# A change to a kernel

A Trainium2 kernel in raw Bass. Each change is traced through the code before it is run; then its result is given, and at the end why.

## The inputs

From the reference program:

~~~python
D_MODEL = 1024
BATCH = 1
SEQ = 512
DEPTH = 1
DEC_BATCH = 8
DEC_SEQ = 8
PAST_LEN = 4096
PAGE_SIZE = 128
M_HEADS = 4
M_DK = D_MODEL // 8
M_DV = D_MODEL // M_HEADS
G_HEADS = 4
G_DK = D_MODEL // 8
G_DV = D_MODEL // G_HEADS
G_RANK = 16
G_TAU = 16.0
D_FF = 2688
CONV_W = 3
PLE_DIM = 256
CHUNK = 64
EPS = 1e-6
MQK_W = M_HEADS * M_DK
MV_W = M_HEADS * M_DV
GK_W = G_HEADS * G_DK
GV_W = G_HEADS * G_DV
IN_SIZES = [MQK_W, MQK_W, MV_W, M_HEADS, M_HEADS, MV_W,
            GK_W, GK_W, GV_W, G_RANK, GV_W,
            D_MODEL, D_MODEL]
N_IN = sum(IN_SIZES)
SPLIT_IDX = [int(v) for v in np.cumsum(IN_SIZES)[:-1]]
kernel_name = "mlstm_gla_gated_hybrid_step"
_drawn_inputs = setup_inputs
def setup_inputs(seed: int = 0) -> dict:
    key = jax.random.key(seed)
    ks = iter(jax.random.split(key, 40))
    def nrm(shape, scale):
        return jax.random.normal(next(ks), shape, jnp.float32) * scale
    def gain(shape):
        return 1.0 + nrm(shape, 0.05)
    d = {}
    d['x_prompt'] = nrm((BATCH, SEQ, D_MODEL), 1.0)
    d['x_sample'] = nrm((DEC_BATCH, DEC_SEQ, D_MODEL), 1.0)
    d['state_mlstm_C'] = nrm((DEPTH, DEC_BATCH, M_HEADS, M_DK, M_DV), 0.05)
    d['state_mlstm_n'] = nrm((DEPTH, DEC_BATCH, M_HEADS, M_DK), 0.5)
    d['state_mlstm_m'] = nrm((DEPTH, DEC_BATCH, M_HEADS), 1.0)
    d['state_gla_S'] = nrm((DEPTH, DEC_BATCH, G_HEADS, G_DK, G_DV), 0.1)
    d['state_ffn_conv'] = nrm((DEPTH, DEC_BATCH, CONV_W - 1, D_FF), 1.0)
    d['p_prompt'] = nrm((DEPTH, BATCH, SEQ, PLE_DIM), 1.0)
    d['p_sample'] = nrm((DEPTH, DEC_BATCH, DEC_SEQ, PLE_DIM), 1.0)
    d['norm_mix_g'] = gain((DEPTH, D_MODEL))
    d['w_in'] = nrm((DEPTH, D_MODEL, N_IN), D_MODEL ** -0.5)
    d['b_mi'] = nrm((DEPTH, M_HEADS), 0.1)
    d['b_mf'] = jnp.linspace(3.0, 6.0, M_HEADS, dtype=jnp.float32)[None, :] + nrm((DEPTH, M_HEADS), 0.1)
    d['g_mnorm'] = gain((DEPTH, MV_W))
    d['w_lr2'] = nrm((DEPTH, G_RANK, GK_W), G_RANK ** -0.5)
    d['b_lr2'] = nrm((DEPTH, GK_W), 0.1)
    d['g_gnorm'] = gain((DEPTH, GV_W))
    d['w_pa'] = nrm((DEPTH, MV_W, D_MODEL), MV_W ** -0.5)
    d['w_pb'] = nrm((DEPTH, GV_W, D_MODEL), GV_W ** -0.5)
    d['w_o'] = nrm((DEPTH, D_MODEL, D_MODEL), 0.5 * D_MODEL ** -0.5)
    d['norm_ffn_g'] = gain((DEPTH, D_MODEL))
    d['w_up'] = nrm((DEPTH, D_MODEL, 2 * D_FF), D_MODEL ** -0.5)
    d['conv_w'] = nrm((DEPTH, CONV_W, D_FF), CONV_W ** -0.5)
    d['conv_b'] = nrm((DEPTH, D_FF), 0.02)
    d['w_down'] = nrm((DEPTH, D_FF, D_MODEL), 0.5 * D_FF ** -0.5)
    d['norm_ple_g'] = gain((DEPTH, D_MODEL))
    d['w_ple_gate'] = nrm((DEPTH, D_MODEL, D_MODEL), D_MODEL ** -0.5)
    d['w_ple_proj'] = nrm((DEPTH, PLE_DIM, D_MODEL), 0.5 * PLE_DIM ** -0.5)
    d['final_norm_g'] = gain((D_MODEL,))
    return d
def setup_inputs(seed=0):
    import zlib
    import numpy as np
    out = dict(_drawn_inputs(seed))
    spreads = {}
    factors = {'g_mnorm': 7.476, 'g_gnorm': 6.989, 'conv_b': 8.0, 'norm_ple_g': 133.857}
    for name, (base, spread) in spreads.items():
        noise = np.random.default_rng([zlib.crc32(name.encode()), seed]).standard_normal(out[name].shape)
        drawn = base * np.exp(spread * noise) if base else spread * noise
        out[name] = __import__('jax').numpy.asarray(drawn.astype(out[name].dtype))
    for name, factor in factors.items():
        out[name] = (out[name] * factor).astype(out[name].dtype)
    return out
~~~

## The kernel

This version passes the check below. Parts that the changes do not touch are left out, as marked.

~~~python
from contextlib import ExitStack
import numpy as np
import concourse.bass as bass
from concourse import mybir
F32 = mybir.dt.float32
F32R = mybir.dt.float32r
I8 = mybir.dt.int8
ALU = mybir.AluOpType
ACT = mybir.ActivationFunctionType
P = 128
D = 1024
KT = D // P
TP, NB, LS = 512, 8, 8
TS = NB * LS
T = TP + TS
HALF = T // 2
EARLY = 6
H = 4
DK, DV = 128, 256
L = 128
NC = TP // L
FF = 2688
FT = FF // P
PLE = 256
PK = PLE // P
RANK = 16
TAU = 16.0
EPS = 1e-6
NY_POOL = 3
NGT = 4
WARM_PRODUCTS = 15
IDLE_PRODUCTS = 7
V_BY_VECTOR = {"mv": (1, 3), "gv": (0, 1, 3)}
UW = 2048
NORM_MIX, NORM_M, NORM_G, NORM_FFN, NORM_PLE, NORM_OUT = range(6)
PROMPT_LEVELS = [64, 32, 16, 8, 4, 2, 1]
SAMPLE_LEVELS = [4, 2, 1]
ZMO, ZGG, ZGA, ZGB = 0, 8, 16, 24
def chunk_span(c):
    return (c * L, L) if c < NC else (TP, TS)
# ... lines 41 to 47 left out
    at = {x: n for n, x in enumerate(units)}
    sched = [("norm_in",)]
    def lo(u):
        if u >= 1 and u + 1 < len(units) and units[u + 1] != ("pgate", 4):
            sched.append(("lo", u + 1))
    def unit(kind, i, after=None, before=()):
# ... lines 54 to 70 left out
    def units_of(kind, n, after):
        for i in range(n):
            unit(kind, i, {0: after.get(2 * i, ()), 1: after.get(2 * i + 1, ())})
# ... lines 74 to 86 left out
    def lpre(c, g):
        return [("lsub", c, g), ("lmul", c, g)]
    def gpre(c):
        return [("gpre", c), ("lsub", c, 0), ("gmul", c), ("lmul", c, 0)]
# ... lines 91 to 134 left out
MID = {("mq", 1, 0): {4: ("rspread", 0)},
       ("up", 0, 0): {KT - 1: ("rsum", 1)}, ("up", 0, 1): {4: ("rspread", 1)},
       ("pgate", 0, 0): {KT: ("rspread", 2)}}
SPANS = [(2 * L, T), (0, 2 * L)]
X_PIECES = [(0, 1), (1, 2), (2, 4), (4, 6), (6, 8)]
SECOND_HALF = {1: 1, 3: 2, 5: 3, 13: 5}
PLE_ORDER = [(0, n) for n in range(KT)] + [(1, (n + 4) % KT) for n in range(KT)]
def chunks_of(n):
    return {3: (2, 3, 4), 4: (0, 1)}.get(n, tuple(range(NC + 1)))
def levels_of(c, g):
    return (PROMPT_LEVELS if c < NC else SAMPLE_LEVELS)[2 * g:2 * g + 2]
def tiles_of(kind, i):
    if kind in ("mv", "gv"):
        return [(kind, (i, c)) for c in range(NC + 1)]
    if kind == "up":
        return [("gate", i), ("val", i)]
    if kind == "down":
        return [("down", i // 2)] if i % 2 else []
    if kind == "pproj":
        return [("pproj", n) for n in range(KT)]
    if kind == "pgate":
        return [("pgate", g) for g in {0: (0, 1), 1: (2, 3), 2: (4, 5, 8, 9), 3: (6, 7, 10, 11),
                                       4: (12, 13), 5: (14, 15)}[i]]
    return [(kind, 2 * i), (kind, 2 * i + 1)]
# ... lines 159 to 174 left out
def build(nc, ins, outs):
# ... lines 176 to 194 left out
    zs = nc.dram_tensor("gate_scratch", [32, P, T], F32).ap()
    hs = nc.dram_tensor("residual_scratch", [KT, P, T], F32).ap()
    with ExitStack() as ctx:
        base = 16512
        where = [base]
        def at(name, shape, dt, offset):
            return nc.alloc_sbuf_tensor_at(name, shape, dt, offset=offset)
        def put(name, shape, dt=F32):
            n = int(np.prod(shape[1:])) * (1 if dt == I8 else 4)
            t = at(name, shape, dt, where[0])
            where[0] += (n + 31) // 32 * 32
            return t
# ... lines 207 to 209 left out
        NMASK = where[0]
# ... lines 211 to 223 left out
        CONVST = where[0]
        convst = put("convst", [P, FT, NB, 2])
        stat = put("stat", [P, 3, NC + 1])
        wraw = put("wraw", [P, 2, UW])
        whi = put("whi", [P, 2, UW], F32R)
        wlo = put("wlo", [P, 2, UW], F32R)
        X = where[0]
        fm = [P, KT, T]
        ahi = at("ahi", fm, F32R, X)
        alo = at("alo", fm, F32R, X + 18432)
        VM = X + 36864
        vm = at("vm", [P, NC + 1, H, DV + 1], F32, VM)
        xT = at("xT", fm, F32, VM)
        VG = VM + 20576
        vg = at("vg", [P, NC + 1, H, DV], F32, VG)
        cst = at("cst", [P, 2, H, DV + 1], F32, VG)
# ... lines 240 to 245 left out
        QM = VG + 20480
# ... lines 247 to 249 left out
        stg = at("stg", [P, 2, T], F32, QM + 9216)
# ... lines 251 to 258 left out
        QG = QM + 18432
# ... lines 260 to 266 left out
        ST = QG + 18432
# ... lines 268 to 278 left out
        QB = G0 + 8192
# ... lines 280 to 285 left out
        MK = QB + 6400 + 1056
# ... lines 287 to 291 left out
        SM = MK + 6912
# ... lines 293 to 300 left out
        both = [(at("both0", [P, 4, P], F32R, VG + 18432), 0), (at("both1", [P, 2, P], F32R, SM + 992), 4),
                (at("both2", [P, 2, P], F32R, CONVST), 6)]
# ... lines 303 to 306 left out
        gt = at("gt", [P, NGT, T], F32, QG + 9216)
        sgt = at("sgt", [P, T], F32, MK)
        bt_t = at("bt_t", [P, 1, T], F32, MK + 2304)
        merged = at("merged", fm, F32, VM)
        mghi = at("mghi", fm, F32R, VG)
        mglo = at("mglo", fm, F32R, QM)
        xr = at("xr", [P, 2, T], F32, VM)
        hst = at("hst", [P, 2, T], F32, VM + 4608)
        achi = at("achi", [P, FT, T], F32R, X + 36864)
        aclo = at("aclo", [P, FT, T], F32R, X + 36864 + FT * T * 4)
        FS = X + 36864 + 2 * FT * T * 4
        GW = 2 + TP + NB * (2 + LS)
        gbuf = at("gbuf", [P, GW], F32, FS)
        cv = at("cv", [P, GW], F32, FS + 2400)
        sg = at("sg", [P, GW], F32, FS + 4800)
        vrs = at("vrs", [P, T], F32, FS + 7200)
        af = at("af", [P, T], F32, FS + 9504)
        acc = at("acc", [P, T], F32, FS + 11808)
        sq2 = at("sq2", [P, T], F32, FS + 14112)
        rsv = at("rsv", [P, T], F32, FS + 16416)
        convout = at("convout", [P, FT, 2 + 2 * NB], F32, FS + 18720)
        sqp = [sq2, af]
        h2 = at("h2", fm, F32, X)
        h3 = at("h3", fm, F32, X + 18432)
        ehi = at("ehi", fm, F32R, X + 36864)
        elo = at("elo", fm, F32R, X + 36864 + 18432)
        pj = at("pj", fm, F32, X + 36864 * 2)
        praw = at("praw", [P, PK, T], F32, X + 18432)
# ... lines 335 to 338 left out
        ps = ctx.enter_context(nc.psum_tensor("ps", [P, 2, 2, 512], F32))
        aux = ctx.enter_context(nc.psum_tensor("aux", [P, 4, 512], F32))
        def sem(name):
            return ctx.enter_context(nc.semaphore(name))
        def sems(name, n):
            return [sem(f"{name}{i}") for i in range(n)]
# ... lines 345 to 354 left out
        split_lo = sem("split_lo")
        half_done = sem("half_done")
        tile_ready = sem("tile_ready")
        tile_free = sems("tile_free", 2)
# ... lines 359 to 366 left out
        dve_step = sem("dve_step")
# ... lines 368 to 434 left out
        xr_in = sems("xr_in", 2)
        h_pre = sem("h_pre")
        c_hi = sem("c_hi")
        c_lo = sem("c_lo")
        hs_out = sems("hs_out", 2)
        ff_g = sem("ff_g")
        ff_cv = sem("ff_cv")
        ff_sg = sem("ff_sg")
        ff_pre = sem("ff_pre")
        ff_hi = sem("ff_hi")
        ff_lo = sem("ff_lo")
        h2_in = sem("h2_in")
        h2_new = sem("h2_new")
# ... lines 448 to 462 left out
        block = ctx.enter_context(nc.Block())
        def two(ap):
            return ap.rearrange("p (a b) -> p a b", a=2)
        def tile(t):
            return ps[:, t % 2, :, 0:HALF]
        def bcast(ap, n, where_):
            shape = list(ap.shape)
            return ap.unsqueeze(where_).broadcast_to(shape[:where_] + [n] + shape[where_:])
        def f32(ap):
            return ap.bitcast(F32)
        def pair_no(which, p):
            return 2 * (which == "g") + p
        ST_LOADED = [16, 80, 96, 160]
        def hm_of(x, k):
            return x[k // 4][:, k % 4, :]
        def both_of(k):
            x, k0 = both[0 if k < 4 else 1 if k < 6 else 2]
            return x[:, k - k0, :]
        def half_of(e):
            return slice(TS * e, TS * (e + 1))
# ... lines 483 to 493 left out
        def m1_no(c):
            return (c + 1) % (NC + 1)
        def pair_of(which):
            return (qt_s, ktok_s, att_s, kh_s, v2_s) if which == "m" else (qt, ktok, att, kh, v2)
        def xl_buffer(c, g, n):
            return (xl01[:, 0], xl01[:, 1], xl2[:, 0], xl3[:, 0])[2 * (g % 2) + n]
# ... lines 500 to 544 left out
        NCONST = 11 * 16
        def raw_count(u):
            return 16 * (u // 2 + 1)
        def width(u):
            kind, i = units[u]
            if kind == "down":
                return 11 * P if i % 2 == 0 else 10 * P
            return UW
        def used(eng, u):
            kind, i = units[u]
            if kind == "down" and i % 2 == 0:
                eng.wait_ge(half_done, i // 2 + 1)
            else:
                eng.wait_ge(tile_ready, tiles_until[u])
        @block.gpsimd
        def _(pool):
            pool.wait_ge(rs_ready, 5)
            lo, hi = SPANS[1]
            for k, (_, n) in enumerate(PLE_ORDER[KT:KT + NY_POOL]):
                pool.wait_ge(y_pre, k + 1)
                nc.gpsimd.tensor_tensor(yt[:, n, lo:hi], yt[:, n, lo:hi], rsv[:, lo:hi], ALU.mult)\
                    .then_inc(yp_ready, 1)
        @block.tensor
        def _(pe):
            def bank(j):
                if use_of[j] > 1:
                    pe.wait_ge(aux_free[bank_of[j]], use_of[j] - 1)
                return aux[:, bank_of[j], :]
            def slot(t):
                if t >= 2:
                    pe.wait_ge(tile_free[t % 2], t // 2)
# ... lines 576 to 607 left out
            def rows_of(x):
                return lambda k: x[:, k, :]
            def mid_stage(s):
                (rsum if s[0] == "rsum" else rspread)(s[1])
            def product(t, blocks, hi, lo, s, start=True, stop=True, ready=None, mid={}, low_part=None):
                for n, (col, k) in enumerate(blocks):
                    if n in mid:
                        mid_stage(mid[n])
                    if ready:
                        for q, before in ready:
                            pe.wait_ge(q, before + k + 1)
                    first, last = start and n == 0, stop and n == len(blocks) - 1
                    wh, wl = whi[:, s, col:col + P], wlo[:, s, col:col + P]
                    for x, w, f, e in ((hi, wh, first, False), (lo, wh, False, False), (hi, wl, False, last)):
                        if w is wl and low_part:
                            continue
                        for a in range(2):
                            mm = nc.tensor.matmul(ps[:, t % 2, a, 0:HALF], w, x(k)[:, a * HALF:(a + 1) * HALF],
                                                  start=f, stop=e)
                if low_part:
                    pe.wait_ge(split_lo, low_part)
                    for n, (col, k) in enumerate(blocks):
                        for a in range(2):
                            mm = nc.tensor.matmul(ps[:, t % 2, a, 0:HALF], wlo[:, s, col:col + P],
                                                  hi(k)[:, a * HALF:(a + 1) * HALF],
                                                  start=False, stop=n == len(blocks) - 1)
                if stop:
                    mm.then_inc(tile_ready, 1)
                if len(blocks) in mid:
                    mid_stage(mid[len(blocks)])
                return mm
            def span_product(t, place, s, low_part, ready=None, mid={}):
                (lo, hi), m = SPANS[place[0]], place[1] % 2
                out = ps[:, t % 2, 0, 0:hi - lo]
                if low_part is None:
                    for k in range(KT):
                        for q, before in ready or ():
                            pe.wait_ge(q, before + k + 1)
                        col = (2 * k + m) * P
                        wh, wl = whi[:, s, col:col + P], wlo[:, s, col:col + P]
                        for x, w, f, e in ((ehi, wh, k == 0, False), (elo, wh, False, False),
                                           (ehi, wl, False, k == KT - 1)):
                            mm = nc.tensor.matmul(out, w, x[:, k, lo:hi], start=f, stop=e)
                else:
                    for k in range(KT):
                        col = (2 * k + m) * P
                        nc.tensor.matmul(out, whi[:, s, col:col + P], ehi[:, k, lo:hi], start=k == 0, stop=False)
                        nc.tensor.matmul(out, whi[:, s, col:col + P], elo[:, k, lo:hi], start=False, stop=False)
                    pe.wait_ge(split_lo, low_part)
                    for k in range(KT):
                        col = (2 * k + m) * P
                        mm = nc.tensor.matmul(out, wlo[:, s, col:col + P], ehi[:, k, lo:hi],
                                              start=False, stop=k == KT - 1)
                mm.then_inc(tile_ready, 1)
                if KT in mid:
                    mid_stage(mid[KT])
            def first_unit(t):
                for k in range(KT):
# ... lines 666 to 681 left out
                    for n in range(2):
# ... lines 683 to 687 left out
                        if k == KT - 1:
                            mm.then_inc(tile_ready, 1)
            pe.wait_ge(ones_set, 1)
            for _ in range(WARM_PRODUCTS):
                nc.tensor.matmul(ps[:, 1, 1, 0:P], ones[:, :], ones[:, :], start=True, stop=True)
            counts = {"lv": 0}
            for s in sched:
                j, t = job_at[s], tile_at.get(s)
                if s[0] == "unit":
                    u = s[1]
                    kind, i = units[u]
                    if u:
                        pe.wait_ge(split_hi, u + 1)
                    if kind == "down":
                        pe.wait_ge(split_lo, u + 1)
                    if kind == "down" and i % 2 == 0:
                        slot(t)
                        product(t, [(b * P, b) for b in range(11)], rows_of(achi), rows_of(aclo), u % 2, stop=False,
                                ready=((ff_hi, 0), (ff_lo, 0)) if i == 0 else None).then_inc(half_done, 1)
                elif s[0] == "tile":
                    u, n = s[1:]
                    kind, i = units[u]
                    w = u % 2
                    mid = MID.get((kind, i, n), {})
# ... lines 712 to 716 left out
                    elif kind in ("mv", "gv"):
# ... lines 718 to 729 left out
                        if n == 0:
                            pe.wait_ge(split_lo, u + 1)
                        for k in range(KT):
                            for x in passes[1]:
                                mm = nc.tensor.matmul(out, x[:, k] if x is not None else both_of(k), wlo[:, w, k * DV:(k + 1) * DV],
                                                      start=False, stop=k == KT - 1)
                        mm.then_inc(tile_ready, 1)
                    elif kind == "down":
                        product(t, [(b * P, 11 + b) for b in range(10)], rows_of(achi), rows_of(aclo), w, start=False,
                                ready=((ff_hi, 0), (ff_lo, 0)) if i == 1 else None)
                    elif kind == "pproj":
                        pe.wait_ge(p_hi, PK)
                        pe.wait_ge(p_lo, PK)
                        product(t, [(k * D + n * P, k) for k in range(PK)], rows_of(phi), rows_of(plo), w,
                                low_part=u + 1 if n == 0 else None)
                    elif kind == "pgate":
                        low = u + 1 if n == 0 and i > 0 else None
                        if i == 0 and n == 0:
                            pe.wait_ge(split_lo, u + 1)
                        span_product(t, PLE_ORDER[tiles_of(kind, i)[n][1]], w, low, ((e_hi, 0), (e_lo, 0)) if (i, n) == (0, 0) else None, mid)
                    else:
                        hi, lo, ready = {
                            "pa": (lambda k: hm_of(hmhi, k), lambda k: hm_of(hmlo, k), ((bt_hi, 0), (bt_lo, 0))),
                            "pb": (rows_of(ahi), rows_of(alo), ((bt_hi, KT), (bt_lo, KT))),
                            "wo": (rows_of(mghi), rows_of(mglo), ((mg_hi, 0), (mg_lo, 0))),
                            "up": (rows_of(ahi), rows_of(alo), ((c_hi, 0), (c_lo, 0))),
                        }.get(kind, (rows_of(ahi), rows_of(alo), None))
                        if kind in ("pa", "pb") and i == 0:
                            first = [(k * 2 * P + n * P, k) for k in range(EARLY)]
                            pe.wait_ge(split_lo, u + 1)
                            product(t, first, hi, lo, w, stop=False, ready=ready)
                            for n2 in range(2) if n == 1 else ():
# ... lines 762 to 766 left out
                        if ready:
                            pe.wait_ge(split_lo, u + 1)
                        product(t, [(k * 2 * P + n * P, k) for k in range(KT)], hi, lo, w, ready=ready, mid=mid,
                                low_part=u + 1 if n == 0 and not ready else None)
# ... lines 771 to 947 left out
        def _(dve):
            V = nc.vector
            n_step = [0]
            def link(ins):
                n_step[0] += 1
                ins.then_inc(dve_step, 1)
                dve.wait_ge(dve_step, n_step[0])
            def job(j):
                dve.wait_ge(aux_ready, j + 1)
                return aux[:, bank_of[j], :]
            def free(ins, j):
                ins.then_inc(aux_free[bank_of[j]], 1)
# ... lines 960 to 963 left out
            V.memset(rscol[:, :], 1.0)
            link(V.memset(rowc[:, :, :], 0.0))
            V.memset(reset[:, 0:TP:L], 0.0)
            V.memset(reset[:, TP:T:LS], 0.0).then_inc(init_done, 1)
            dve.wait_ge(init_done, 1)
            lv = 0
            ng = {"gt": 0, "stg": 0, "tn": 0, "vs": 0}
            def lo_part(u):
                s, n = u % 2, width(u)
                dve.wait_ge(split_hi, u + 1)
                V.tensor_tensor(wlo[:, s, 0:n], wraw[:, s, 0:n], f32(whi[:, s, 0:n]), ALU.subtract)\
                    .then_inc(split_lo, 1)
            def lo_half(u, half):
                s, n = u % 2, width(u) // 2
                cols = slice(half * n, (half + 1) * n)
                dve.wait_ge(split_hi, u + 1)
                i = V.tensor_tensor(wlo[:, s, cols], wraw[:, s, cols], f32(whi[:, s, cols]), ALU.subtract)
                if half == 1:
                    i.then_inc(split_lo, 1)
            def rsum(n, j):
                ms, y, t = stat[:, 0, :], rscol[:, :] if n == 0 else stat[:, 1, :], stat[:, 2, :]
# ... lines 985 to 1011 left out
            def rspread(n, j):
# ... lines 1013 to 1024 left out
                dve.sem_inc(rs_ready, 1)
            def split_lo_of(dst, src, hi, done):
                V.tensor_tensor(dst, src, f32(hi), ALU.subtract).then_inc(done, 1)
            def add_square(n, x):
                if n == 0:
                    link(V.tensor_tensor(acc[:, :], x, x, ALU.mult))
                else:
                    link(V.tensor_tensor(sq2[:, :], x, x, ALU.mult))
                    i = V.tensor_tensor(acc[:, :], acc[:, :], sq2[:, :], ALU.add)
                    if n == KT - 1:
                        i.then_inc(sq_sum, 1)
                    else:
                        link(i)
            def evac(kind, i, t):
                dve.wait_ge(tile_ready, t + 1)
                full, fr = tile(t), tile_free[t % 2]
                if kind in ("mq", "mk", "gq", "gk"):
                    dst = {"mq": mq, "mk": mk, "gq": gq, "gk": gk}[kind][:, i, :]
                    c = DK ** -0.5 if kind in ("mk", "gq") else 1.0
                    ins_ = V.scalar_tensor_tensor(two(dst), full, c, two(rs[:, :]), ALU.mult, ALU.mult)
                    ins_.then_inc(fr, 1)
                    dve.wait_ge(fr, t // 2 + 1)
                    dve.sem_inc(fm_ready, 1)
                elif kind in ("mo", "gg", "ga", "gb"):
                    k = ng["stg"]
                    ng["stg"] += 1
                    if k >= 2:
                        dve.wait_ge(stg_out[k % 2], 16 * (k // 2))
                    V.tensor_tensor(two(stg[:, k % 2, :]), full, two(rs[:, :]), ALU.mult).then_inc(fr, 1)
                elif kind == "pa":
                    g = gt_take()
                    V.tensor_tensor(two(merged[:, i, :]), full, two(gt[:, g % NGT, :]), ALU.mult).then_inc(fr, 1)
                    dve.wait_ge(fr, t // 2 + 1)
                    dve.sem_inc(gt_used, 1)
                elif kind == "pb":
# ... lines 1060 to 1062 left out
                    g = gt_take()
                    V.tensor_tensor(two(gt[:, g % NGT, :]), full, two(gt[:, g % NGT, :]), ALU.mult).then_inc(fr, 1)
                    dve.wait_ge(fr, t // 2 + 1)
                    link(V.tensor_tensor(merged[:, i, :], merged[:, i, :], gt[:, g % NGT, :], ALU.add))
                    dve.sem_inc(gt_used, 1)
# ... lines 1068 to 1070 left out
                elif kind == "wo":
# ... lines 1072 to 1074 left out
                    x = hst[:, i % 2, :]
                    V.tensor_tensor(two(x), full, two(xr[:, i % 2, :]), ALU.add).then_inc(fr, 1)
                    dve.wait_ge(fr, t // 2 + 1)
                    dve.sem_inc(h_pre, 1)
                    add_square(i, x)
                    dve.wait_ge(c_hi, i + 1)
                    V.scalar_tensor_tensor(alo[:, i, :], x, gains[:, NORM_FFN, i:i + 1], f32(ahi[:, i, :]),
                                           ALU.mult, ALU.subtract).then_inc(c_lo, 1)
                elif kind == "gate":
                    if i >= 1:
                        dve.wait_ge(ff_g, 2 * i)
                    p0, p1 = ps[:, t % 2, 0, :], ps[:, t % 2, 1, :]
                    n1 = TP - HALF
                    tail = gbuf[:, 2 + TP:].rearrange("p (b s) -> p b s", s=2 + LS)
                    if i == 0:
                        dve.wait_ge(convst_in, 16)
                        V.memset(gbuf[:, 0:2], 0.0)
                    V.tensor_copy(tail[:, :, 0:2], convst[:, i, :, :])
                    V.tensor_tensor(gbuf[:, 2:2 + HALF], p0[:, 0:HALF], rsv[:, 0:HALF], ALU.mult)
                    V.tensor_tensor(gbuf[:, 2 + HALF:2 + TP], p1[:, 0:n1], rsv[:, HALF:TP], ALU.mult)
                    V.tensor_tensor(tail[:, :, 2:], p1[:, n1:HALF].rearrange("p (b s) -> p b s", s=LS),
                                    rsv[:, TP:].rearrange("p (b s) -> p b s", s=LS), ALU.mult).then_inc(fr, 1)
                    dve.wait_ge(fr, t // 2 + 1)
                    dve.sem_inc(ff_g, 1)
                    n = GW - 2
                    c = cv[:, 2:]
                    link(V.tensor_scalar(c, gbuf[:, 2:], convw[:, 2, i:i + 1], convb[:, i:i + 1], ALU.mult, ALU.add))
                    link(V.scalar_tensor_tensor(c, gbuf[:, 1:1 + n], convw[:, 1, i:i + 1], c, ALU.mult, ALU.add))
                    V.scalar_tensor_tensor(c, gbuf[:, 0:n], convw[:, 0, i:i + 1], c, ALU.mult, ALU.add)\
                        .then_inc(ff_cv, 1)
                elif kind == "val":
                    V.tensor_tensor(two(vrs[:, :]), full, two(rsv[:, :]), ALU.mult).then_inc(fr, 1)
                    dve.wait_ge(ff_sg, i + 1)
                    link(V.tensor_tensor(cv[:, 2:], cv[:, 2:], sg[:, 2:], ALU.mult))
                    dve.wait_ge(fr, t // 2 + 1)
                    tail = cv[:, 2 + TP:].rearrange("p (b s) -> p b s", s=2 + LS)
                    V.tensor_tensor(af[:, 0:TP], cv[:, 2:2 + TP], vrs[:, 0:TP], ALU.mult)
                    V.tensor_tensor(af[:, TP:].rearrange("p (b s) -> p b s", s=LS), tail[:, :, 2:],
                                    vrs[:, TP:].rearrange("p (b s) -> p b s", s=LS), ALU.mult).then_inc(ff_pre, 1)
                    dve.wait_ge(ff_hi, i + 1)
                    split_lo_of(aclo[:, i, :], af[:, :], achi[:, i, :], ff_lo)
                    dve.wait_ge(ff_lo, i + 1)
                elif kind == "down":
                    if i == 0:
                        dve.wait_ge(p_hi, PK)
                        V.tensor_tensor(plo[:, :, :], praw[:, :, :], f32(phi[:, :, :]), ALU.subtract)\
                            .then_inc(p_lo, PK)
                        dve.wait_ge(h2_in, 16)
                    x = h2[:, i, :]
                    V.tensor_tensor(two(x), full, two(x), ALU.add).then_inc(fr, 1)
                    dve.wait_ge(fr, t // 2 + 1)
                    dve.sem_inc(h2_new, 1)
                    add_square(i, x)
                elif kind == "pproj":
                    if i < KT // 2:
                        V.tensor_copy(two(pj[:, i, :]), full).then_inc(fr, 1)
                    dve.wait_ge(e_hi, i + 1)
                    V.scalar_tensor_tensor(elo[:, i, :], h2[:, i, :], gains[:, NORM_PLE, i:i + 1],
                                           f32(ehi[:, i, :]), ALU.mult, ALU.subtract).then_inc(e_lo, 1)
                elif kind == "pgate":
# ... lines 1135 to 1137 left out
                    V.tensor_tensor(sgp[:, g % 2, 0:hi - lo], ps[:, t % 2, 0, 0:hi - lo], rsv[:, lo:hi], ALU.mult)\
                        .then_inc(fr, 1)
                    dve.wait_ge(fr, t // 2 + 1)
                    dve.sem_inc(pg_pre, 1)
                    if g in SECOND_HALF:
# ... lines 1143 to 1153 left out
            def merge_ple(g):
                n, (lo, hi) = PLE_ORDER[g][1], SPANS[g // KT]
                x = sgp[:, g % 2, 0:hi - lo]
                if g == 0:
                    dve.wait_ge(pj_ready, KT // 2)
                dve.wait_ge(pg_sig, g + 1)
                link(V.tensor_tensor(x, x, pj[:, n, lo:hi], ALU.mult))
                V.tensor_tensor(h3[:, n, lo:hi], x, h2[:, n, lo:hi], ALU.add).then_inc(h3_new, 1)
# ... lines 1162 to 1174 left out
            def yout(n):
                lo, hi = SPANS[0]
                V.scalar_tensor_tensor(yt[:, n, lo:hi], h3[:, n, lo:hi], gains[:, NORM_OUT, n:n + 1],
                                       rsv[:, lo:hi], ALU.mult, ALU.mult).then_inc(y_ready, 1)
            def gt_take():
                k = ng["gt"]
                ng["gt"] += 1
                dve.wait_ge(gt_sig, k + 1)
                return k
            def tnorm(which, c):
# ... lines 1185 to 1188 left out
                S = [nsm[:, k, 0:hn] for k in range(6)]
# ... lines 1190 to 1207 left out
            def tnorm_apply(which, c):
# ... lines 1209 to 1211 left out
                S = [nsm[:, k, 0:hn] for k in range(6)]
# ... lines 1213 to 1227 left out
            for s in sched:
# ... lines 1229 to 1323 left out
                elif s[0] == "rows" and s[1] == 0:
                    dve.wait_ge(const_in, NCONST)
                    dve.wait_ge(misc_rows, 48)
                    R = [x[:, :] for x in rowt]
# ... lines 1328 to 1358 left out
                    def spread(dst, row, k):
                        for lo, hi, n, w, c0 in ((0, TP, NC, L, 0), (TP, T, NB, LS, NC)):
                            V.tensor_tensor(dst[:, lo:hi].rearrange("p (c s) -> p c s", s=w),
                                            row[:, lo:hi].rearrange("p (c s) -> p c s", s=w),
                                            bcast(rowc[:, k, c0:c0 + n], w, 2), ALU.add)
# ... lines 1364 to 1524 left out
                        def late(x):
                            return x.rearrange("p h (b s) -> p h b s", s=2 * w)[:, :, :, w:]
# ... lines 1527 to 1637 left out
        def _(act):
            A = nc.scalar
            n_step = [0]
            def link(ins):
                n_step[0] += 1
                ins.then_inc(act_step, 1)
                act.wait_ge(act_step, n_step[0])
            def hi_part(u):
                s, n = u % 2, width(u)
                act.wait_ge(raw_in[s], raw_count(u))
                if u >= 2:
                    used(act, u - 2)
                A.activation(whi[:, s, 0:n], wraw[:, s, 0:n], ACT.Copy).then_inc(split_hi, 1)
            def root(src, dst, done):
                A.activation(dst, src, ACT.Sqrt).then_inc(done, 1)
            gate_use = []
            for s in sched:
                if s[0] == "bt":
                    gate_use.append(((ZMO if s[1] == "m" else ZGG) + s[2], s[1] == "g"))
                elif s[0] == "tile" and units[s[1]][0] in ("pa", "pb"):
                    kind, i = tiles_of(*units[s[1]])[s[2]]
                    gate_use.append(((ZGA if kind == "pa" else ZGB) + i, False))
            ng = {"gt": 0, "gl": 0, "stg": 0, "tn": 0, "lv": 0}
            def gate_load():
                k = ng["gl"]
                if k >= len(gate_use):
                    return
                ng["gl"] += 1
                if k >= NGT:
                    act.wait_ge(gt_used, k - NGT + 1)
                z = gate_use[k][0]
                act.wait_ge(stg_out[z % 2], 16 * (z // 2 + 1))
                act.dma_start(gt[:, k % NGT, :], zs[z, :, :]).then_inc(gt_in[k % NGT], 16)
            def gate_sigmoid():
                k = ng["gt"]
                ng["gt"] += 1
                act.wait_ge(gt_in[k % NGT], 16 * (k // NGT + 1))
                silu = gate_use[k][1]
                if silu:
                    m = sum(x[1] for x in gate_use[:k])
                    if m:
                        act.wait_ge(silu_used, m)
                A.activation(sgt[:, :] if silu else gt[:, k % NGT, :], gt[:, k % NGT, :], ACT.Sigmoid).then_inc(gt_sig, 1)
            def square(g):
                n, (lo, hi) = PLE_ORDER[g][1], SPANS[g // KT]
# ... lines 1683 to 1693 left out
            def state_load(q):
                if q == 2:
                    for k in range(4):
                        act.wait_ge(st_out[0][k], 16 * 2)
                    act.wait_ge(cp_out, 32)
                src = ins["C_in"] if q < 2 else ins["S_in"]
                for e in range(2):
                    act.dma_start(st[e][:, :, 0:DV], src[2 * (q % 2) + e, :, :, :]).then_inc(st_in[e], 16)
            def state_reload(q, i):
                src = ins["C_in"] if q < 2 else ins["S_in"]
                for e in range(2):
                    act.wait_ge(st_out[e][i], 16 * q)
                    act.dma_start(st[e][:, i:NB:4, 0:DV], src[2 * (q % 2) + e, :, i:NB:4, :]).then_inc(st_in[e], 16)
            def copy_out(j, dst, src_p, wd):
                act.wait_ge(aux_ready, j + 1)
                i = A.activation(dst, aux[0:src_p, bank_of[j], 0:wd], ACT.Copy)
                i.then_inc(aux_free[bank_of[j]], 1)
                act.wait_ge(aux_free[bank_of[j]], use_of[j])
                act.sem_inc(h_out, 1)
# ... lines 1713 to 1718 left out
            for s in sched:
                j, t = job_at[s], tile_at.get(s)
                if s[0] == "norm_in":
                    for n, (k0, k1) in enumerate(X_PIECES):
                        act.wait_ge(x_in[n], 16)
                        for k in range(k0, k1):
                            A.activation(ahi[:, k, :], xT[:, k, :], ACT.Copy, scale=gains[:, NORM_MIX, k:k + 1])\
                                .then_inc(a_hi, 1)
                            if k == 0:
                                act.wait_ge(raw_first, 16)
                                A.activation(whi[:, 0, 0:UW // 2], wraw[:, 0, 0:UW // 2], ACT.Copy).then_inc(hi_first, 1)
                            elif k == 3:
                                act.wait_ge(raw_in[0], 16)
                                A.activation(whi[:, 0, UW // 2:], wraw[:, 0, UW // 2:], ACT.Copy).then_inc(split_hi, 1)
                    for k in range(KT):
                        if k >= 2:
# ... lines 1735 to 1741 left out
                        hi_part(u + 1)
                elif s[0] == "split":
                    hi_part(s[1])
                elif s[0] == "tile":
                    kind, i = tiles_of(*units[s[1]])[s[2]]
                    tt = t
                    if kind in ("mv", "gv"):
                        h, c = i
                        if c in V_BY_VECTOR[kind]:
                            continue
                        t0, ln = chunk_span(c)
                        if kind == "mv" and h == 0 and c == 0:
                            act.wait_ge(a_lo, KT)
# ... lines 1755 to 1761 left out
                        if kind == "mv" and h == 0 and c == 2:
                            state_load(0)
                        act.wait_ge(tile_ready, tt + 1)
                        if c == NC:
                            if h:
# ... lines 1767 to 1771 left out
                        A.activation(dst, ps[:, tt % 2, 0, 0:DV], ACT.Copy, scale=rscol[:, c:c + 1])\
                            .then_inc(tile_free[tt % 2], 1)
                        act.wait_ge(tile_free[tt % 2], tt // 2 + 1)
                        act.sem_inc(v_ready, 1)
# ... lines 1776 to 1967 left out
def pack(w, width):
    k, n = w.shape
    v = w.reshape(k // P, P, n // width, width).transpose(2, 1, 0, 3)
    return np.ascontiguousarray(v).reshape(n // width, P, k // P * width)
def vec(g):
    return np.ascontiguousarray(g.reshape(-1, P).T)
# ... lines 1974 to 1988 left out
def kernel(x_prompt, x_sample, state_mlstm_C, state_mlstm_n, state_mlstm_m, state_gla_S,
# ... lines 1990 to 1995 left out
    def tokens(p, s):
        x = np.concatenate([a(p).reshape(TP, -1), a(s).reshape(TS, -1)], axis=0)
        return np.ascontiguousarray(x.T.reshape(-1, P, T).transpose(1, 0, 2))
# ... lines 1999 to 2001 left out
    col = {n: w[:, o[k]:o[k + 1]] for k, n in enumerate(
        ("mq", "mk", "mv", "mi", "mf", "mo", "gq", "gk", "gv", "glr", "gg", "ga", "gb"))}
# ... lines 2004 to 2007 left out
    up = a(w_up)[0].reshape(D, 2, FT, P).transpose(0, 2, 1, 3).reshape(D, 2 * FF)
# ... lines 2009 to 2028 left out
    ins = {n: nc.dram_tensor(f"in_{n}", x.shape, mybir.dt.from_np(x.dtype), kind="ExternalInput").ap()
# ... lines 2030 to 2032 left out
    outs = {n: nc.dram_tensor(f"out_{n}", s, F32, kind="ExternalOutput").ap() for n, s in shapes.items()}
# ... lines 2034 to 2047 left out
~~~

## The check

Each version is built for the chip and then run in the instruction-level simulator with its race detector on. The run must end, and the outputs must be finite and agree with the reference within bounds. A version can fail by a data race, a semaphore race, a deadlock, NaN or inf, wrong values, a read of memory that it has not written, or a refusal by the build. The simulator fills memory that was never written with NaN and refuses most reads of bytes that still belong to an earlier tile. The race detector takes semaphore waits and drains, with what follows from them, as order. Queue order serves between TensorE's matmuls and transposes, except in the row-tile case below; on another engine it does not order a compute instruction's write after an earlier compute instruction's read, whatever the distance. It also counts as data races, when nothing orders them, two engines on one PSUM bank and 32-partition quadrant, reads included; two matmuls from different row tiles of one tiling mode into one bank and quadrant; and two Pool instructions in which different Q7 cores both read or both write the same 16 partitions, the cores being counted from each operand's start partition. A wait on an engine's compute instruction covers its earlier compute instructions. Most reads of SBUF or PSUM bytes last written under another tensor's name are refused, padding included.

## Change 1, to the kernel above

~~~diff
--- before.py
+++ after.py
@@ -14,6 +14,7 @@
 TS = NB * LS
 T = TP + TS
 HALF = T // 2
+WIDE = 256
 EARLY = 6
 H = 4
 DK, DV = 128, 256
@@ -229,8 +230,8 @@
         wlo = put("wlo", [P, 2, UW], F32R)
         X = where[0]
         fm = [P, KT, T]
-        ahi = at("ahi", fm, F32R, X)
-        alo = at("alo", fm, F32R, X + 18432)
+        apair = at("apair", [P, 2, KT, T], F32R, X)
+        ahi, alo = apair[:, 0], apair[:, 1]
         VM = X + 36864
         vm = at("vm", [P, NC + 1, H, DV + 1], F32, VM)
         xT = at("xT", fm, F32, VM)
@@ -312,8 +313,8 @@
         mglo = at("mglo", fm, F32R, QM)
         xr = at("xr", [P, 2, T], F32, VM)
         hst = at("hst", [P, 2, T], F32, VM + 4608)
-        achi = at("achi", [P, FT, T], F32R, X + 36864)
-        aclo = at("aclo", [P, FT, T], F32R, X + 36864 + FT * T * 4)
+        acpair = at("acpair", [P, 2, FT, T], F32R, X + 36864)
+        achi, aclo = acpair[:, 0], acpair[:, 1]
         FS = X + 36864 + 2 * FT * T * 4
         GW = 2 + TP + NB * (2 + LS)
         gbuf = at("gbuf", [P, GW], F32, FS)
@@ -325,6 +326,7 @@
         sq2 = at("sq2", [P, T], F32, FS + 14112)
         rsv = at("rsv", [P, T], F32, FS + 16416)
         convout = at("convout", [P, FT, 2 + 2 * NB], F32, FS + 18720)
+        wide = at("wide", [P, WIDE], F32, FS + 20256)
         sqp = [sq2, af]
         h2 = at("h2", fm, F32, X)
         h3 = at("h3", fm, F32, X + 18432)
@@ -438,6 +440,8 @@
         c_lo = sem("c_lo")
         hs_out = sems("hs_out", 2)
         ff_g = sem("ff_g")
+        wide_ready = sem("wide_ready")
+        wide_used = sem("wide_used")
         ff_cv = sem("ff_cv")
         ff_sg = sem("ff_sg")
         ff_pre = sem("ff_pre")
@@ -636,6 +640,24 @@
                 if len(blocks) in mid:
                     mid_stage(mid[len(blocks)])
                 return mm
+            def wide_product(t, blocks, pair, s, start=True, stop=True, ready=None, mid={}):
+                low_half, rest = ps[:, t % 2, 0, 0:WIDE], ps[:, t % 2, 1, 0:T - WIDE]
+                side_by_side = ps[:, t % 2, 0, :].rearrange("p (e c) -> p e c", e=2)
+                for n, (col, k) in enumerate(blocks):
+                    if n in mid:
+                        mid_stage(mid[n])
+                    for q, before in ready or ():
+                        pe.wait_ge(q, before + k + 1)
+                    first, last = start and n == 0, stop and n == len(blocks) - 1
+                    wh, wl = whi[:, s, col:col + P], wlo[:, s, col:col + P]
+                    nc.tensor.matmul(rest, wh, pair[:, 0, k, WIDE:], start=first, stop=False)
+                    nc.tensor.matmul(rest, wh, pair[:, 1, k, WIDE:], start=False, stop=False)
+                    nc.tensor.matmul(side_by_side, wh, pair[:, :, k, 0:WIDE], start=first, stop=False)
+                    nc.tensor.matmul(rest, wl, pair[:, 0, k, WIDE:], start=False, stop=last)
+                    mm = nc.tensor.matmul(low_half, wl, pair[:, 0, k, 0:WIDE], start=False, stop=last)
+                if stop:
+                    mm.then_inc(tile_ready, 1)
+                return mm
             def span_product(t, place, s, low_part, ready=None, mid={}):
                 (lo, hi), m = SPANS[place[0]], place[1] % 2
                 out = ps[:, t % 2, 0, 0:hi - lo]
@@ -702,7 +724,7 @@
                         pe.wait_ge(split_lo, u + 1)
                     if kind == "down" and i % 2 == 0:
                         slot(t)
-                        product(t, [(b * P, b) for b in range(11)], rows_of(achi), rows_of(aclo), u % 2, stop=False,
+                        wide_product(t, [(b * P, b) for b in range(11)], acpair, u % 2, stop=False,
                                 ready=((ff_hi, 0), (ff_lo, 0)) if i == 0 else None).then_inc(half_done, 1)
                 elif s[0] == "tile":
                     u, n = s[1:]
@@ -735,7 +757,7 @@
                                                       start=False, stop=k == KT - 1)
                         mm.then_inc(tile_ready, 1)
                     elif kind == "down":
-                        product(t, [(b * P, 11 + b) for b in range(10)], rows_of(achi), rows_of(aclo), w, start=False,
+                        wide_product(t, [(b * P, 11 + b) for b in range(10)], acpair, w, start=False,
                                 ready=((ff_hi, 0), (ff_lo, 0)) if i == 1 else None)
                     elif kind == "pproj":
                         pe.wait_ge(p_hi, PK)
@@ -748,11 +770,18 @@
                             pe.wait_ge(split_lo, u + 1)
                         span_product(t, PLE_ORDER[tiles_of(kind, i)[n][1]], w, low, ((e_hi, 0), (e_lo, 0)) if (i, n) == (0, 0) else None, mid)
                     else:
+                        if kind == "up":
+                            if n == 0:
+                                pe.wait_ge(split_lo, u + 1)
+                            wide_product(t, [(k * 2 * P + n * P, k) for k in range(KT)], apair, w,
+                                         ready=((c_hi, 0), (c_lo, 0)) if (i, n) == (0, 0) else None, mid=mid)
+                            if KT in mid:
+                                mid_stage(mid[KT])
+                            continue
                         hi, lo, ready = {
                             "pa": (lambda k: hm_of(hmhi, k), lambda k: hm_of(hmlo, k), ((bt_hi, 0), (bt_lo, 0))),
                             "pb": (rows_of(ahi), rows_of(alo), ((bt_hi, KT), (bt_lo, KT))),
                             "wo": (rows_of(mghi), rows_of(mglo), ((mg_hi, 0), (mg_lo, 0))),
-                            "up": (rows_of(ahi), rows_of(alo), ((c_hi, 0), (c_lo, 0))),
                         }.get(kind, (rows_of(ahi), rows_of(alo), None))
                         if kind in ("pa", "pb") and i == 0:
                             first = [(k * 2 * P + n * P, k) for k in range(EARLY)]
@@ -967,7 +996,7 @@
             V.memset(reset[:, TP:T:LS], 0.0).then_inc(init_done, 1)
             dve.wait_ge(init_done, 1)
             lv = 0
-            ng = {"gt": 0, "stg": 0, "tn": 0, "vs": 0}
+            ng = {"gt": 0, "stg": 0, "tn": 0, "vs": 0, "wide": 0}
             def lo_part(u):
                 s, n = u % 2, width(u)
                 dve.wait_ge(split_hi, u + 1)
@@ -1035,6 +1064,18 @@
                         i.then_inc(sq_sum, 1)
                     else:
                         link(i)
+            def add_wide(dst, t):
+                ng["wide"] += 1
+                dve.wait_ge(wide_ready, ng["wide"])
+                V.tensor_tensor(dst, ps[:, t % 2, 0, 0:WIDE], wide[:, :], ALU.add).then_inc(tile_free[t % 2], 1)
+                dve.wait_ge(tile_free[t % 2], t // 2 + 1)
+                dve.sem_inc(wide_used, 1)
+            def fr_wide(dst, x, t):
+                ng["wide"] += 1
+                dve.wait_ge(wide_ready, ng["wide"])
+                V.tensor_tensor(dst, x, wide[:, :], ALU.add).then_inc(tile_free[t % 2], 1)
+                dve.wait_ge(tile_free[t % 2], t // 2 + 1)
+                dve.sem_inc(wide_used, 1)
             def evac(kind, i, t):
                 dve.wait_ge(tile_ready, t + 1)
                 full, fr = tile(t), tile_free[t % 2]
@@ -1083,18 +1124,17 @@
                 elif kind == "gate":
                     if i >= 1:
                         dve.wait_ge(ff_g, 2 * i)
-                    p0, p1 = ps[:, t % 2, 0, :], ps[:, t % 2, 1, :]
-                    n1 = TP - HALF
+                    rest = ps[:, t % 2, 1, 0:T - WIDE]
                     tail = gbuf[:, 2 + TP:].rearrange("p (b s) -> p b s", s=2 + LS)
                     if i == 0:
                         dve.wait_ge(convst_in, 16)
                         V.memset(gbuf[:, 0:2], 0.0)
                     V.tensor_copy(tail[:, :, 0:2], convst[:, i, :, :])
-                    V.tensor_tensor(gbuf[:, 2:2 + HALF], p0[:, 0:HALF], rsv[:, 0:HALF], ALU.mult)
-                    V.tensor_tensor(gbuf[:, 2 + HALF:2 + TP], p1[:, 0:n1], rsv[:, HALF:TP], ALU.mult)
-                    V.tensor_tensor(tail[:, :, 2:], p1[:, n1:HALF].rearrange("p (b s) -> p b s", s=LS),
-                                    rsv[:, TP:].rearrange("p (b s) -> p b s", s=LS), ALU.mult).then_inc(fr, 1)
-                    dve.wait_ge(fr, t // 2 + 1)
+                    V.tensor_tensor(gbuf[:, 2 + WIDE:2 + TP], rest[:, 0:TP - WIDE], rsv[:, WIDE:TP], ALU.mult)
+                    V.tensor_tensor(tail[:, :, 2:], rest[:, TP - WIDE:].rearrange("p (b s) -> p b s", s=LS),
+                                    rsv[:, TP:].rearrange("p (b s) -> p b s", s=LS), ALU.mult)
+                    add_wide(gbuf[:, 2:2 + WIDE], t)
+                    link(V.tensor_tensor(gbuf[:, 2:2 + WIDE], gbuf[:, 2:2 + WIDE], rsv[:, 0:WIDE], ALU.mult))
                     dve.sem_inc(ff_g, 1)
                     n = GW - 2
                     c = cv[:, 2:]
@@ -1103,10 +1143,11 @@
                     V.scalar_tensor_tensor(c, gbuf[:, 0:n], convw[:, 0, i:i + 1], c, ALU.mult, ALU.add)\
                         .then_inc(ff_cv, 1)
                 elif kind == "val":
-                    V.tensor_tensor(two(vrs[:, :]), full, two(rsv[:, :]), ALU.mult).then_inc(fr, 1)
+                    V.tensor_tensor(vrs[:, WIDE:], ps[:, t % 2, 1, 0:T - WIDE], rsv[:, WIDE:], ALU.mult)
+                    add_wide(vrs[:, 0:WIDE], t)
+                    V.tensor_tensor(vrs[:, 0:WIDE], vrs[:, 0:WIDE], rsv[:, 0:WIDE], ALU.mult)
                     dve.wait_ge(ff_sg, i + 1)
                     link(V.tensor_tensor(cv[:, 2:], cv[:, 2:], sg[:, 2:], ALU.mult))
-                    dve.wait_ge(fr, t // 2 + 1)
                     tail = cv[:, 2 + TP:].rearrange("p (b s) -> p b s", s=2 + LS)
                     V.tensor_tensor(af[:, 0:TP], cv[:, 2:2 + TP], vrs[:, 0:TP], ALU.mult)
                     V.tensor_tensor(af[:, TP:].rearrange("p (b s) -> p b s", s=LS), tail[:, :, 2:],
@@ -1121,8 +1162,9 @@
                             .then_inc(p_lo, PK)
                         dve.wait_ge(h2_in, 16)
                     x = h2[:, i, :]
-                    V.tensor_tensor(two(x), full, two(x), ALU.add).then_inc(fr, 1)
-                    dve.wait_ge(fr, t // 2 + 1)
+                    V.tensor_tensor(x[:, WIDE:], ps[:, t % 2, 1, 0:T - WIDE], x[:, WIDE:], ALU.add)
+                    link(V.tensor_tensor(x[:, 0:WIDE], x[:, 0:WIDE], ps[:, t % 2, 0, 0:WIDE], ALU.add))
+                    fr_wide(x[:, 0:WIDE], x[:, 0:WIDE], t)
                     dve.sem_inc(h2_new, 1)
                     add_square(i, x)
                 elif kind == "pproj":
@@ -1657,7 +1699,7 @@
                 elif s[0] == "tile" and units[s[1]][0] in ("pa", "pb"):
                     kind, i = tiles_of(*units[s[1]])[s[2]]
                     gate_use.append(((ZGA if kind == "pa" else ZGB) + i, False))
-            ng = {"gt": 0, "gl": 0, "stg": 0, "tn": 0, "lv": 0}
+            ng = {"gt": 0, "gl": 0, "stg": 0, "tn": 0, "lv": 0, "wide": 0}
             def gate_load():
                 k = ng["gl"]
                 if k >= len(gate_use):
@@ -1745,6 +1787,12 @@
                 elif s[0] == "tile":
                     kind, i = tiles_of(*units[s[1]])[s[2]]
                     tt = t
+                    if kind in ("gate", "val", "down"):
+                        act.wait_ge(tile_ready, t + 1)
+                        if ng["wide"]:
+                            act.wait_ge(wide_used, ng["wide"])
+                        ng["wide"] += 1
+                        A.activation(wide[:, :], ps[:, t % 2, 0, WIDE:], ACT.Copy).then_inc(wide_ready, 1)
                     if kind in ("mv", "gv"):
                         h, c = i
                         if c in V_BY_VECTOR[kind]:
~~~

### Trace

1. Hunks in diff order:
   - `WIDE = 256`; with T = 576, the rest is 320 columns.
   - `apair` replaces `ahi`/`alo` at X. `acpair` replaces `achi`/`aclo` at X + 36864.
   - New `wide` [P, 256] F32 at FS + 20256.
   - New semaphores `wide_ready` and `wide_used`.
   - `wide_product`: bank (t%2, 1) takes 320 columns, and bank (t%2, 0) takes 2 × 256.
   - Both down halves and "up" call it. "up" leaves the `hi, lo, ready` table.
   - Vector: a "wide" counter, `add_wide` and `fr_wide`. Evacuations of gate, val and down are rewritten.
   - Scalar: a "wide" counter, and a copy of columns 256:512 of bank (t%2, 0) into `wide`.

2. Layout. `apair` holds 2·8·576·4 = 36864 bytes, so its second half starts at X + 18432, as `alo` did. `acpair` holds 2·21·576·4 = 96768 bytes, and FS starts right after it. Writers and readers go through slices of the same tensor, so the name agrees. `convout` takes 21·18·4 = 1512 bytes from FS + 18720 and ends at FS + 20232, below `wide`, which ends at FS + 21280. Growth is 1 KiB. Most tensors of earlier phases at those bytes stand on lines left out, so no claim is made about them.

3. Are the new matmul operands legal? `pair[:, :, k, 0:WIDE]` is [128, 2, 256], 512 moving elements, which is the limit. Its outer step is 4608 elements for `apair` and 12096 for `acpair`, inside 16 bits. The output is 512 fp32 in one bank, 2 KiB. Partitions come from dim 0 only. These hold.

4. Is the sum right? In bank 0, columns 0:256 collect wh·hi plus wl·hi, and columns 256:512 collect wh·lo. Bank 1 collects all three terms for tokens 256 to 575. For n = 0, `start=first` comes once per bank: on `rest` for bank 1, and on `side_by_side` for bank 0 before `low_half`. The later matmuls accumulate. The second down half passes `start=False`, so it adds to the first. Columns 256:512 get no stop of their own; the Trainium skill's PSUM page says last_mm has no observable effect on hardware, so on a chip the sum stands.

5. Does "up" lose a wait? The first tile has `ready` on c_hi and c_lo up to 8, which covers all later tiles. `split_lo` is waited at n == 0 for each unit. For mid stages, n = 7 is served inside the loop, 4 likewise, and KT by the caller. Nothing is lost in the printed lines.

6. Gate, t any. Vector waits `tile_ready` t+1 and reads only bank (t%2, 1) through `rest`. Scalar waits the same value and reads bank (t%2, 0). These are different banks. `add_wide` then runs `dve.wait_ge(wide_ready, ng["wide"])` before reading bank 0, so Scalar's read has completed. It increments `tile_free` once, waits it at t // 2 + 1, and only then increments `wide_used`. The product with rsv reads gbuf after that wait and is itself linked before `ff_g`. Ordered.

7. Val. `vrs[:, WIDE:]` comes from bank 1, then `add_wide` reads bank 0 after `wide_ready`. The in-place multiply by rsv follows the `tile_free` wait. The link on `cv` is a later Vector instruction, and its wait covers that multiply before `af` reads `vrs`. The removed `dve.wait_ge(fr, ...)` is replaced by the one in `add_wide`.

8. The `wide` buffer. Trip 1: Scalar has ng 0, no wait, and writes; Vector waits 1 and sets `wide_used` to 1. Trip 2: Scalar waits `wide_used` ≥ 1 before rewriting. Gate and val make 42 trips over i = 0..20, then 8 down trips make 50. On trip 50 Scalar waits 49. Each increment has one meaning and both counts follow the same tile order. No semaphore race or cycle shows here.

9. Down, i = 0, trip 43. Vector does:
   - `dve.wait_ge(tile_ready, t + 1)` at the head of `evac`;
   - `x[:, WIDE:]` from bank (t%2, 1);
   - `link(V.tensor_tensor(x[:, 0:WIDE], x[:, 0:WIDE], ps[:, t % 2, 0, 0:WIDE], ALU.add))`;
   - then `fr_wide`, which holds the first wait on `wide_ready`.

   Is the third line ordered against Scalar's `A.activation(wide[:, :], ps[:, t % 2, 0, WIDE:], ACT.Copy)`? Scalar waits `tile_ready` t+1 and `wide_used` 42, raised by the last val evacuation. Vector's read of bank 0 waits `tile_ready`; for i = 0 also p_hi and h2_in, neither of which is this copy's increment. Its link concerns only `dve_step`.

10. Could an order come the other way? Scalar's copy for this tile waits for nothing that Vector raises after its bank 0 read; `wide_used` 43 comes only later, from `fr_wide`. So two engines read bank (t%2, 0), all four quadrants, with no order between them. Columns are disjoint, 0:256 against 256:512, but the PSUM page counts a collision by bank and quadrant, reads included. Trips 44 to 50 repeat it, with a wait on `wide_used` that concerns only the preceding tile.

11. Remaining place: is the PE safe to overwrite this tile? `fr_wide` raises `tile_free` after both reads, since it waits `wide_ready` and follows the linked read. The values of h2 are also right: old + columns 0:256 + `wide`. The flaw is one of order alone.

12. Weighing: up, gate and val hold through the wait in `add_wide`. The down evacuation reads bank 0 before any wait on `wide_ready`, while Scalar reads the same bank from the same `tile_ready`. The missing order exists on every schedule, so the detector should report a PSUM bank conflict at the first down tile. Wrong values or a hang do not follow from the printed lines. The forecast is a data race.

Verdict before the run: it fails with a data race (chance of passing: 4 in 100).

### Result

The version failed with a data race.

~~~text
PsumBankConflict: PSUM bank conflict (core 0): Activation READ(ps) and the earlier DVE READ(ps) both use PSUM bank 2, partitions 0-31, and nothing orders them: the earlier instruction is DVE instruction #1231 and engine Activation is only synchronized with DVE instructions through #1228.
Prior Instruction I-12535 : DVE TensorTensor out=[dt.float32@h2_163_set+576:[[4608, 128], [1, 256]]] in=[dt.float32@h2_163_set+576:[[4608, 128], [1, 256]], dt.float32@ps_set+1024:[[2048, 128], [1, 256]]] op=AluOpType.add  update:S[dve_step]++1
Current Instruction I-14306 : ACT Activation wait:S[wide_used]>=43 out=[dt.float32@wide_162_set:[[256, 128], [1, 256]]] in=[dt.float32@ps_set+1280:[[2048, 128], [1, 256]], 0, 1, 0] func=ActivationFunctionType.Copy  update:S[wide_ready]++1
Prior Instruction Traceback:
  File 
~~~

## Trying a fix

Steps 9 and 10 found this fault. `h2_163_set+576` is i = 1, `ps_set+1024` is its bank 2, and `wide_used` >= 43 marks trip 44. Step 12's first-tile forecast was early: i = 0's `p_hi` wait likely ordered that pair. The bank 0 read needs `wide_ready` first.

~~~diff
--- before.py
+++ after.py
@@ -1164,4 +1164,5 @@
                     x = h2[:, i, :]
                     V.tensor_tensor(x[:, WIDE:], ps[:, t % 2, 1, 0:T - WIDE], x[:, WIDE:], ALU.add)
+                    dve.wait_ge(wide_ready, ng["wide"] + 1)
                     link(V.tensor_tensor(x[:, 0:WIDE], x[:, 0:WIDE], ps[:, t % 2, 0, 0:WIDE], ALU.add))
                     fr_wide(x[:, 0:WIDE], x[:, 0:WIDE], t)
~~~

The counter is still one short before `fr_wide`, so trips 43 to 50 wait for exactly their own copy before Vector reads the bank. The same wait already stood one instruction later, and Scalar needs nothing from between, so no cycle is added. `add_wide` already waits first. The remaining risk is a later tensor on left-out lines sharing the bytes of `wide`, or a fault hidden after the first down tiles. A pass is likely. Chance of passing: 82 in 100.

The patched version passed the check.

The pass confirms that the wait on `wide_ready` was enough to order Vector's bank 0 read. The patch puts that read after Scalar's copy on all eight down tiles. It gives up only the overlap of that read with Scalar's copy, and the bank 1 add stays ahead of the wait. That `p_hi` ordered tile i = 0 remains a guess at left-out lines. The patched version was not run on a chip.

## Why change 1 failed

The deciding rule is the one of the check and of the Trainium skill's PSUM page: two engines on one bank and quadrant need an order between them, reads included, even at disjoint columns. Before the change Scalar had no printed read of these tiles, so Vector's `tile_ready` wait was enough.

On a chip the fault does harm where the reads overlap: that page measured `PSUM_COLLISION` and mostly wrong data.

The trace in hindsight. The forecast was right. Steps 9 and 10 decided it: both reads are released by `tile_ready`, and from i = 1 on no printed wait ties one to the other.

Step 12 is not borne out in "at the first down tile": the reported pair belongs to the second, i = 1.

Step 9 set `p_hi` aside for i = 0 as not "this copy's increment". A later increment on a Scalar compute instruction would cover an earlier copy too. The lines that raise `p_hi` are left out, so whether it gave the order at i = 0 stays unproved. Step 10's "with no order between them" is not borne out for trip 43; it holds for trip 44, the one reported.

The failing run showed the missing order but tested no values. The patched version passed with the layout of step 2 unchanged, so the bytes of `wide` and the sums held in the simulator as well.

To carry over. When a second engine starts evacuating part of a PSUM bank, check in each rewritten evacuation branch that every access by the first engine to the same bank and quadrant, even a read of disjoint columns, is ordered against the second engine's read. Either engine may go first, as long as a wait in the other covers it.
